# A change to a kernel

A Trainium2 kernel in raw Bass. Each change is traced through the code before it is run; then its result is given, and at the end why.

## The inputs

From the reference program:

~~~python
D_MODEL = 1024
BATCH = 1
SEQ = 512
DEPTH = 2
N_MIXERS = 2
N_CONV_LAYERS = (DEPTH + N_MIXERS - 1) // N_MIXERS
N_ATTN_LAYERS = DEPTH // N_MIXERS
NORM_EPS = 1e-6
CONV_WIDTH = 3
HEAD_DIM = 64
HEADS_PER_GROUP = D_MODEL // HEAD_DIM
DILATED_GROUPS = ((128, 1), (512, 4), (2048, 16))
N_ATTN_GROUPS = len(DILATED_GROUPS)
QKV_WIDTH = N_ATTN_GROUPS * 3 * HEADS_PER_GROUP * HEAD_DIM
ROPE_THETA = 10000.0
N_EXPERT_GROUPS = 4
EXPERTS_PER_GROUP = 4
N_EXPERTS = N_EXPERT_GROUPS * EXPERTS_PER_GROUP
FINE_TOP_K = 2
EXPERT_FF = D_MODEL // 2
kernel_name = "hybrid_shortconv_dilated_attn_hmoe"
_drawn_inputs = setup_inputs
def setup_inputs(seed: int = 0) -> dict:
    key = jax.random.key(seed)
    ks = jax.random.split(key, 20)
    f32 = jnp.float32
    nrm = lambda k, shape, s: jax.random.normal(k, shape, f32) * s
    d_s = D_MODEL ** -0.5
    return {
        "x": nrm(ks[0], (BATCH, SEQ, D_MODEL), 1.0),
        "positions": jnp.broadcast_to(jnp.arange(SEQ, dtype=jnp.int32), (BATCH, SEQ)),
        "norm_mix": 1.0 + nrm(ks[1], (DEPTH, D_MODEL), 0.05),
        "norm_ffn": 1.0 + nrm(ks[2], (DEPTH, D_MODEL), 0.05),
        "norm_final": 1.0 + nrm(ks[3], (D_MODEL,), 0.05),
        "conv_w_in": nrm(ks[4], (N_CONV_LAYERS, D_MODEL, 3 * D_MODEL), d_s),
        "conv_w": nrm(ks[5], (N_CONV_LAYERS, CONV_WIDTH, D_MODEL), CONV_WIDTH ** -0.5),
        "conv_w_out": nrm(ks[6], (N_CONV_LAYERS, D_MODEL, D_MODEL), d_s),
        "attn_w_qkv": nrm(ks[7], (N_ATTN_LAYERS, D_MODEL, QKV_WIDTH), d_s),
        "attn_w_o": nrm(ks[8], (N_ATTN_LAYERS, D_MODEL, D_MODEL), d_s),
        "w_coarse": nrm(ks[9], (DEPTH, D_MODEL, N_EXPERT_GROUPS), d_s),
        "b_coarse": nrm(ks[10], (DEPTH, N_EXPERT_GROUPS), 0.01),
        "w_fine": nrm(ks[11], (DEPTH, N_EXPERT_GROUPS, D_MODEL, EXPERTS_PER_GROUP), d_s),
        "b_fine": nrm(ks[12], (DEPTH, N_EXPERT_GROUPS, EXPERTS_PER_GROUP), 0.01),
        "w_gate": nrm(ks[13], (DEPTH, N_EXPERTS, D_MODEL, EXPERT_FF), d_s),
        "w_up": nrm(ks[14], (DEPTH, N_EXPERTS, D_MODEL, EXPERT_FF), d_s),
        "w_down": nrm(ks[15], (DEPTH, N_EXPERTS, EXPERT_FF, D_MODEL), EXPERT_FF ** -0.5),
    }
def setup_inputs(seed=0):
    import zlib
    import numpy as np
    out = dict(_drawn_inputs(seed))
    spreads = {}
    factors = {'b_coarse': 6.709, 'b_fine': 3.953}
    for name, (base, spread) in spreads.items():
        noise = np.random.default_rng([zlib.crc32(name.encode()), seed]).standard_normal(out[name].shape)
        drawn = base * np.exp(spread * noise) if base else spread * noise
        out[name] = __import__('jax').numpy.asarray(drawn.astype(out[name].dtype))
    for name, factor in factors.items():
        out[name] = (out[name] * factor).astype(out[name].dtype)
    return out
~~~

## The kernel

This version passes the check below. Parts that the changes do not touch are left out, as marked.

~~~python
from contextlib import ExitStack
import numpy as np
import concourse.bass as bass
from concourse import mybir
ALU = mybir.AluOpType
ACT = mybir.ActivationFunctionType
AX = mybir.AxisListType
F = mybir.dt.float32
FR = mybir.dt.float32r
BF = mybir.dt.bfloat16
I32 = mybir.dt.int32
P = 128
D = 1024
S = 512
NT = S // P
KD = D // P
FF = 512
KF = FF // P
NG, NPG = 4, 4
NE = NG * NPG
HD = 64
NATT = 3
KB = 1024
EPS = 1e-6
NEG = -1e30
CAND = NE * NT
MAX_ITEMS = NE + 2 * S // P
MIN_ITEMS = NE
ITEM_COLS = 32
KEYS = S + 2 * P
# ... lines 31 to 35 left out
def build(nc, x, positions, norm_mix, norm_ffn, norm_final, conv_w_in, conv_w, conv_w_out, attn_w_qkv,
# ... lines 37 to 52 left out
    with ExitStack() as ctx:
        base = -(-nc.sbuf_base // 64) * 64
        def at(name, shape, dt, off):
            return nc.alloc_sbuf_tensor_at(name, shape, dt, offset=base + int(off))
        A, B = 0, 16 * KB
        C = B + 32 * KB
        DR = C + 32 * KB
        E = DR + 24 * KB
        FG = E + int(72.25 * KB)
# ... lines 62 to 65 left out
        xT_hi_all = at("xT_hi_all", [P, KD, S], FR, B)
        xT_lo_all = at("xT_lo_all", [P, KD, S], FR, B + 16 * KB)
# ... lines 68 to 85 left out
        hn = [at(f"hn{i}", [P, D], F, FG + 4 * KB * i) for i in range(2)]
        gain = at("gain", [P, D], F, FG + 8 * KB)
# ... lines 88 to 97 left out
        def temp(name, shape, dt=F):
            n = 4 * int(np.prod(shape[1:]))
            t = at(name, shape, dt, rt_off[0])
            rt_off[0] += -(-n // 32) * 32
            assert rt_off[0] <= E + int(56.25 * KB)
            return t
        g_off = [G]
        def keep(name, shape, dt=F):
            n = (2 if dt == BF else 4) * int(np.prod(shape[1:]))
            t = at(name, shape, dt, g_off[0])
# ... lines 108 to 125 stand in the diff
        rstd = keep("rstd", [P, NT])
        neghalf = keep("neghalf", [P, 1])
# ... lines 128 to 130 left out
        gates = keep("gates", [P, 2, NT])
# ... lines 132 to 134 left out
        dest_col = keep("dest_col", [P, 1], I32)
        items = keep("items", [1, ITEM_COLS + 2], I32)
# ... lines 137 to 143 stand in the diff
        def start_temp(name, shape, dt=F):
            t = at(name, shape, dt, s_off[0])
            s_off[0] += -(-4 * int(np.prod(shape[1:])) // 32) * 32
            return t
# ... lines 148 to 155 left out
        row_i = start_temp("row_i", [P, 1], I32)
        row_m = start_temp("row_m", [P, 1], I32)
# ... lines 158 to 190 stand in the diff
        ps = ctx.enter_context(nc.psum_tensor("ps", [P, 8, 512], F))
        def sem(name):
            return ctx.enter_context(nc.semaphore(name))
        gain_in = sem("gain_in")
        x_in = [sem(f"x_in{r}") for r in range(NT)]
        sp_passed, pool_passed, dve_passed = sem("sp_passed"), sem("pool_passed"), sem("dve_passed")
        pos_in, conv_in = sem("pos_in"), sem("conv_in")
        router_in = sem("router_in")
# ... lines 199 to 204 left out
        ssq_ready, rstd_ready, hn_ready, h_ready = sem("ssq_ready"), sem("rstd_ready"), sem("hn_ready"), sem("h_ready")
        x_turned, x_hi, x_lo = sem("x_turned"), sem("x_hi"), sem("x_lo")
# ... lines 207 to 211 left out
        hn_stored = [sem(f"hn_stored{i}") for i in range(2)]
        out_stored = [sem(f"out_stored{i}") for i in range(2)]
        rope_in, rope_added, qk_turned, qkT_ready, v_ready = (
            sem("rope_in"), sem("rope_added"), sem("qk_turned"), sem("qkT_ready"), sem("v_ready"))
        pads_cleared = sem("pads_cleared")
        q_padded, inverted, scaled = sem("q_padded"), sem("inverted"), sem("scaled")
        scored, masked, expd, p_turned, pt_a, pt_b, pv_done, o_stored = (
# ... lines 219 to 224 stand in the diff
            sem("pos_done"), sem("onehots"), sem("list_step"), sem("valid_ready"),
            sem("rank_done"), sem("item_oh_ready"), sem("items_done"))
        routed = sem("routed")
        M = []
        for l in range(2):
            M.append({k: sem(f"m{l}_{k}") for k in (
# ... lines 231 to 255 left out
        def _(sp):
# ... lines 257 to 276 left out
            def later_weights(l):
                with sp.Fori(0, NE - 2) as i:
                    gate_up(l, i + 1, 4, i)
# ... lines 280 to 286 stand in the diff
                    down(l, expert(i), 8, i)
                down(l, expert(later), 4, later)
            def y_back(l):
                later = later_items(sp)
                sp.wait_ge(M[l]["ystored"], later * 16 + 16)
                sp.sem_inc(sp_passed, 1)
# ... lines 293 to 296 left out
            def qkv_unit(j, rev, chunk):
                col = (chunk % NATT) * (3 * D) + (chunk // NATT) * 512 + (j % 6 // 2) * D
                dense(U_QKV + j, rev, w_qkv_v[:, 4 * (j % 2):4 * (j % 2) + 4, bass.ds(col, 512)])
# ... lines 300 to 309 stand in the diff
            for r in range(NT):
                sp.dma_start(h[:, r, :], x_v[:, r, :]).then_inc(x_in[r], 16)
                if r == 0:
# ... lines 313 to 323 stand in the diff
                dense(U_OUT + j, 0, w_out_v[:, 4 * (j % 2):4 * (j % 2) + 4, 512 * (j // 2):512 * (j // 2) + 512])
            def store_rows(first):
                for r in range(NT):
                    sp.wait_ge(hn_ready, first + r + 1)
                    sp.dma_start(hn_dram[r * P:(r + 1) * P, :], hn[r % 2][:, :]).then_inc(hn_stored[r % 2], 16)
            sp.wait_ge(mix_lo, 8)
# ... lines 330 to 364 left out
        def _(pool):
            steps = [0]
            def after(ins):
                steps[0] += 1
                ins.then_inc(pool_step, 1)
                pool.wait_ge(pool_step, steps[0])
            def rstd_tile(first, r):
                pool.wait_ge(ssq_ready, first + r + 1)
                after(pool.tensor_scalar(msq[:, r:r + 1], ssq[:, r:r + 1], 1.0 / D, EPS, ALU.mult, ALU.add))
                pool.tensor_tensor(rstd[:, r:r + 1], msq[:, r:r + 1], neghalf[:, :], ALU.pow).then_inc(rstd_ready, 1)
            def rstd_tiles(first):
                for r in range(NT):
                    rstd_tile(first, r)
# ... lines 378 to 394 stand in the diff
            pool.iota(dest_id[:, :, :], pattern=[[S, 2], [P, NT]], base=-2 * S, channel_multiplier=1, allow_small_or_imprecise_dtypes=True)
            pool.iota(cand_c[:, :], pattern=[[0, 1]], base=0, channel_multiplier=1, allow_small_or_imprecise_dtypes=True)
            pool.iota(row_i[:, :], pattern=[[0, 1]], base=0, channel_multiplier=1)
            pool.iota(dil0[:, :, :], pattern=[[0, 32], [1, 4]], base=0, channel_multiplier=0,
                      allow_small_or_imprecise_dtypes=True).then_inc(consts_ready, 1)
            rstd_tiles(0)
            after(pool.memset(mask[:, :, :], 0.0))
            for r in range(NT):
# ... lines 403 to 405 left out
                after(pool.affine_select(out=win, in_=win, compare_op=ALU.is_ge, fill=NEG, base=P - r,
                                         pattern=[[1, NT], [4, P]], channel_multiplier=-4))
                last = pool.affine_select(out=mask[:, r, S:S + P], in_=mask[:, r, S:S + P], compare_op=ALU.is_ge,
                                          fill=NEG, base=0, pattern=[[-1, P]], channel_multiplier=1)
            pool.wait_ge(rows_ready, 1)
            for r in range(NT):
                last = pool.affine_select(out=mask[:, r, S + P:KEYS], in_=dil[:, :, :].rearrange("p b q -> p (b q)"),
                                          compare_op=ALU.is_ge, fill=NEG, base=0, pattern=[[-1, P]],
                                          channel_multiplier=1)
# ... lines 415 to 421 stand in the diff
                for stored in hn_stored:
# ... lines 423 to 456 left out
            def rope_sum(g4):
                for r in range(NT):
                    pool.wait_ge(rope_in, g4 + r + 1)
# ... lines 460 to 466 stand in the diff
                with pool.Fori(0, NATT) as g:
# ... lines 468 to 471 left out
                pool.wait_ge(qkT_ready, s * 24 + 24 + 4)
# ... lines 473 to 479 stand in the diff
        def _(act):
            def hi(uc, rev=0):
                act.wait_ge(raw_in[uc % RAW], rev * 32 + (uc // RAW + 1) * 16)
                act.wait_ge(unit_done, rev * 6 + uc + 1)
                act.activation(W_hi[uc % SPLIT][:, :, :], raw[uc % RAW][:, :, :], ACT.Copy).then_inc(split_hi, 1)
            def square(r, first, ready, count):
                act.wait_ge(ready, count)
                if first + r:
                    act.wait_ge(ssq_ready, first + r)
                act.activation(square_out[:, :], h[:, r, :], ACT.Square,
                               accum_out=ssq[:, r:r + 1]).then_inc(ssq_ready, 1)
            def turn_hi(stage, r):
                act.wait_ge(x_turned, 4 * min(stage, 3) + r + 1)
                act.activation(xT_hi_all[:, :, r * P:(r + 1) * P],
                               ps[:, 2 * r:2 * r + 2, :].rearrange("p a (k n) -> p (a k) n", n=P), ACT.Copy
                               ).then_inc(x_hi, 1)
            def squares_and_turn(stage, first, ready):
                for r in range(NT):
                    if r == NT - 1:
                        turn_hi(stage, 0)
                    square(r, first, *ready(r))
                for r in range(1, NT):
# ... lines 502 to 507 stand in the diff
                act.wait_ge(s["done"], rev * 6 + c + 1)
                act.activation(MW_hi[c % MSPLIT][:, :, :], m_raw[c % MRAW][:, :, :], ACT.Copy).then_inc(s["hi"], 1)
# ... lines 510 to 569 left out
            with act.Fori(0, 2) as c:
                for q in range(3):
                    hi(2 * q + 2, c)
                    for b in range(4):
                        if q == 0:
                            wait_in_block(act, c, 0, b)
                            act.activation(c_gate[:, b, :], ps[:, b, :], ACT.Copy).then_inc(c_ready, 1)
                        if q == 2:
                            act.wait_ge(gated, c * 4 + b + 1 + 4)
                            act.activation(mixT_hi[:, bass.ds(c * 4 + b, 1), :].rearrange("p a n -> p (a n)"),
                                           conv_o[:, b, :], ACT.Copy).then_inc(mix_hi, 1)
# ... lines 581 to 587 stand in the diff
            hi(U_QKV + 1)
            squares_and_turn(2, 8, lambda r: (h_ready, 4 + r + 1))
            def softmax_exp(w, s32):
                act.wait_ge(masked, s32 + w + 1 + 2)
                act.activation(prob[w % 2][:, :], prob[w % 2][:, :], ACT.Exp, bias=neg_max[:, w:w + 1],
                               scale=-1.0, accum_out=denom[:, w:w + 1]).then_inc(expd, 1)
# ... lines 594 to 636 left out
            for j in range(4):
                act.activation(xT_hi_all[:, 2 * j:2 * j + 2, :].rearrange("p a n -> p (a n)"), out_blocks(j), ACT.Copy
# ... lines 639 to 645 stand in the diff
                square(r, 16, h_ready, 12 + r + 1)
        @block.vector
        def _(dve):
            steps = [0]
            def after(ins):
                steps[0] += 1
                ins.then_inc(dve_step, 1)
                dve.wait_ge(dve_step, steps[0])
# ... lines 654 to 686 left out
            def turn_lo(stage, r):
                dve.wait_ge(x_hi, 4 * stage + r + 1)
                sl = slice(r * P, (r + 1) * P)
                dve.tensor_tensor(xT_lo_all[:, :, sl],
                                  ps[:, 2 * r:2 * r + 2, :].rearrange("p a (k n) -> p (a k) n", n=P),
                                  xT_hi_all[:, :, sl].bitcast(F), ALU.subtract).then_inc(x_lo, 1)
            def norm_and_turn(k, first, stage, made):
                for r in range(made, NT):
                    norm_row(k, first, r)
                    if r == NT - 1 and stage == 0:
                        lo(0)
                    if r >= 1:
# ... lines 699 to 799 stand in the diff
                dve.tensor_tensor(MW_lo[c % MSPLIT][:, :, :], m_raw[c % MRAW][:, :, :],
                                  MW_hi[c % MSPLIT][:, :, :].bitcast(F), ALU.subtract).then_inc(s["lo"], 1)
# ... lines 802 to 885 left out
            after(dve.tensor_scalar(row_m[:, :], row_i[:, :], 3, None, ALU.bitwise_and))
# ... lines 887 to 900 stand in the diff
                def link(ins, k):
                    ins.then_inc(dve_step, 1)
                    dve.wait_ge(dve_step, c * (4 * conv_chain) + (base_step + k + 1))
                for q in range(3):
# ... lines 905 to 929 left out
                    if q == 2:
                        for b in range(4):
# ... lines 932 to 934 left out
                            dve.tensor_tensor(dst, conv_o[:, b, :], src, ALU.subtract).then_inc(mix_lo, 1)
                    lo(2 * q + 3, c)
# ... lines 937 to 948 stand in the diff
            combine(0, 2, 8)
            router_split(1)
# ... lines 951 to 997 left out
            for j in range(4):
                dve.wait_ge(x_hi, 12 + j + 1)
                dve.tensor_tensor(xT_lo_all[:, 2 * j:2 * j + 2, :].rearrange("p a n -> p (a n)"), out_blocks(j),
                                  xT_hi_all[:, 2 * j:2 * j + 2, :].rearrange("p a n -> p (a n)").bitcast(F),
                                  ALU.subtract).then_inc(x_lo, 1)
            lo(54)
# ... lines 1004 to 1014 stand in the diff
        def _(pe):
            def turn_rows(first):
                for r in range(NT):
                    pe.wait_ge(hn_ready, first + r + 1)
                    for k in range(KD):
                        rows = hn[r % 2][:, k * P:(k + 1) * P]
                        ins = pe.transpose(ps[:, 2 * r + k // 4, (k % 4) * P:(k % 4 + 1) * P], rows, ident[:, :])
                    ins.then_inc(x_turned, 1)
            def project(u0, xh, xl, split, halves):
                for c in range(2):
                    for kh in range(2):
# ... lines 1026 to 1029 left out
                        for r in range(NT):
# ... lines 1031 to 1033 left out
                                              W_lo[u % 2][:, k, :], kh == 0 and k == 0, kh == 1 and k == 3)
                            if kh == 1 and r < NT - 1:
# ... lines 1036 to 1076 stand in the diff
                xl = xT_lo_all[:, 0:2, :].rearrange("p a (k n) -> p (a k) n", n=P)
                ah, al = (t[:, 2, :].rearrange("p (k n) -> p k n", n=P) for t in (xT_hi_all, xT_lo_all))
# ... lines 1079 to 1142 left out
            with pe.Fori(0, 2) as c:
                for q in range(3):
                    for kh in range(2):
                        uc = 2 * q + kh
                        pe.wait_ge(split_lo, c * 6 + RAW + uc + 1)
                        for b in range(4):
# ... lines 1149 to 1154 left out
                                              kh == 0 and k == 0, kh == 1 and k == 3)
                            if kh == 1 and b < 3:
# ... lines 1157 to 1163 stand in the diff
            pe.sem_inc(v_ready, 4)
            pe.sem_inc(rope_added, 2)
# ... lines 1166 to 1172 left out
            with pe.Fori(0, 2) as s:
# ... lines 1174 to 1231 left out
                for w in range(32):
# ... lines 1233 to 1239 left out
                    for n in range(6):
                        ins = pe.transpose(ps[:, 4 + n // 4, (n % 4) * P:(n % 4 + 1) * P],
                                           prob[w % 2][:, n * P:(n + 1) * P], ident[:, :])
# ... lines 1243 to 1249 stand in the diff
        "attn_w_o", "w_coarse", "b_coarse", "w_fine", "b_fine", "w_gate", "w_up", "w_down"]
def kernel(**inputs):
# ... lines 1252 to 1263 left out
~~~

## The check

Each version is built for the chip and then run in the instruction-level simulator with its race detector on. The run must end, and the outputs must be finite and agree with the reference within bounds. A version can fail by a data race, a semaphore race, a deadlock, NaN or inf, wrong values, a read of memory that it has not written, or a refusal by the build. The simulator fills memory that was never written with NaN and refuses most reads of bytes that still belong to an earlier tile.

## Change 1, to the kernel above

~~~diff
--- before.py
+++ after.py
@@ -108,18 +108,23 @@
             g_off[0] += -(-n // 32) * 32
             return t
         ident = keep("ident", [P, P])
-        below = keep("below", [P, P])
-        ones = keep("ones", [P, P])
+        ones_r = keep("ones_r", [P, P], FR)
+        ones = ones_r[:, :].bitcast(F)
         iota_f = keep("iota_f", [P, P])
         mask = keep("mask", [P, NT, KEYS], BF)
         cos_t = keep("cos_t", [P, NT, HD])
         sin_t = keep("sin_t", [P, NT, HD])
-        conv_rows = keep("conv_rows", [24, P])
         conv_c = keep("conv_c", [P, 24])
         wc_raw = keep("wc_raw", [P, KD, NG])
         wf_raw = keep("wf_raw", [P, NG, KD, NPG])
         wr2 = keep("wr2", [P, KD, 40], FR)
         wr = keep("wr", [P, KD, 20])
+        gain_p = keep("gain_p", [P, KD])
+        fold = keep("fold", [40, 20])
+        below_r = keep("below_r", [P, P], FR)
+        tie = keep("tie", [P, 16])
+        cand_at = keep("cand_at", [P, CAND])
+        earlier = keep("earlier", [CAND, CAND])
         bias_r = keep("bias_r", [P, 20])
         ssq = keep("ssq", [P, NT])
         msq = keep("msq", [P, NT])
@@ -137,7 +142,6 @@
         dest_id = keep("dest_id", [P, 2, NT])
         cand_j = keep("cand_j", [P, 1])
         cand_c = keep("cand_c", [P, 1])
-        rank4 = keep("rank4", [P, 4])
         exp512 = keep("exp512", [P, NE])
         assert base + g_off[0] <= nc.sbuf_usable_end, (base + g_off[0], nc.sbuf_usable_end)
         s_off = [E + int(56.25 * KB)]
@@ -158,33 +162,31 @@
         row_mf = start_temp("row_mf", [P, 1])
         dil = start_temp("dil", [P, 32, 4])
         dil0 = start_temp("dil0", [P, 32, 4])
-        lgT = at("lgT", [40, S], F, FG + 12 * KB)
+        below = start_temp("below", [P, P])
+        conv_rows = start_temp("conv_rows", [24, P])
+        cand_key = start_temp("cand_key", [P, CAND])
+        own_key = start_temp("own_key", [P, 1])
+        lgT = at("lgT", [40, S], F, E + int(48.25 * KB))
         lg = temp("lg", [P, NT, 20])
-        m1 = temp("m1", [P, NT])
-        m2 = temp("m2", [P, NT])
+        beats = at("beats", [P, NT * 5, 4, 4], F, FG + 12 * KB)
+        place = temp("place", [P, NT, 5, 4])
+        best = temp("best", [P, NT, 5])
         t4 = temp("t4", [P, NT, NG])
         oh_g = temp("oh_g", [P, NT, NG])
-        t16 = temp("t16", [P, NT, NG, NPG])
-        fsel = temp("fsel", [P, NT, NPG])
-        o1 = temp("o1", [P, NT, NPG])
-        o2 = temp("o2", [P, NT, NPG])
-        e1 = temp("e1", [P, NT, NG, NPG])
-        e2 = temp("e2", [P, NT, NG, NPG])
-        used = temp("used", [P, NT, NE])
+        e12 = temp("e12", [P, 2, NT, NE])
+        apart = temp("apart", [P, NT, NE])
+        used = temp("used", [P, NT, NE], FR)
+        slot_base = temp("slot_base", [P, NT, NE])
         row_count = temp("row_count", [P, NE])
-        row_counts = temp("row_counts", [P, NT, NE])
+        row_counts = temp("row_counts", [P, NE, NT], FR)
         ptop = temp("ptop", [P, NT])
         ex = temp("ex", [P, NT])
         rs = temp("rs", [P, NT])
-        slot_f = temp("slot_f", [P, 2, NT])
         slot_i = temp("slot_i", [P, 2, NT], I32)
         lane_i = temp("lane_i", [P, 2, NT], I32)
-        blk_i = temp("blk_i", [P, 2, NT], I32)
-        exp_i = temp("exp_i", [P, 2, NT], I32)
-        lane_f = temp("lane_f", [P, 2, NT])
         cand_f = temp("cand_f", [P, 2, NT])
-        lane_oh = [at(f"lane_oh{i}", [P, P], FR, FG + 14 * KB + 512 * i) for i in range(2)]
-        blk_oh = [temp(f"blk_oh{i}", [P, CAND], FR) for i in range(2)]
+        lane_oh = at("lane_oh", [P, 2, NT, P], FR, B + 28 * KB)
+        blk_oh = at("blk_oh", [P, 2, NT, CAND], FR, B + 26 * KB)
         valid = temp("valid", [P, 1])
         item_oh = temp("item_oh", [CAND, ITEM_COLS + 1])
         item_v = temp("item_v", [CAND, 1])
@@ -219,6 +221,7 @@
             sem("scored"), sem("masked"), sem("expd"), sem("p_turned"), sem("pt_a"), sem("pt_b"),
             sem("pv_done"), sem("o_stored"))
         logits_copied, logits_turned = sem("logits_copied"), sem("logits_turned")
+        row_scaled = sem("row_scaled")
         wr_ready, logits_done, ex_in, ex_out, used_ready = (
             sem("wr_ready"), sem("logits_done"), sem("ex_in"), sem("ex_out"), sem("used_ready"))
         pos_done, onehots, list_step, valid_ready, rank_done, item_oh_ready, items_done = (
@@ -280,7 +283,7 @@
                     down(l, i, 8, i)
                 sp.wait_ge(routed, 2 * l + 2)
                 def expert(i):
-                    return sp.value_load(items[0:1, bass.ds(i, 1)], min_val=0, max_val=CAND - 1) % NE
+                    return sp.value_load(items[0:1, bass.ds(i, 1)], min_val=0, max_val=CAND - 1) // NPG
                 later = later_items(sp)
                 with sp.Fori(NE - 2, later) as i:
                     gate_up(l, expert(i + 1), 4, i)
@@ -300,10 +303,12 @@
             def norm_gain(k):
                 sp.dma_start(gain[:, :], gains[k].to_broadcast([P, D])).then_inc(gain_in, 16)
             def router_weights(l):
-                sp.dma_start(wc_raw[:, :, :], w_coarse[l].rearrange("(p k) g -> p k g", k=KD)).then_inc(router_in, 16)
+                sp.dma_start(wc_raw[:, :, :], w_coarse[l].rearrange("(k p) g -> p k g", p=P)).then_inc(router_in, 16)
                 for g in range(NG):
-                    sp.dma_start(wf_raw[:, g, :, :], w_fine[l, g].rearrange("(p k) e -> p k e", k=KD)
+                    sp.dma_start(wf_raw[:, g, :, :], w_fine[l, g].rearrange("(k p) e -> p k e", p=P)
                                  ).then_inc(router_in, 16)
+                sp.dma_start(gain_p[:, :], norm_ffn[l].rearrange("(k p) -> p k", p=P),
+                             allow_slow_non_contiguous=True).then_inc(router_in, 16)
                 sp.dma_start(bias_r[:, 0:NG], b_coarse[l:l + 1, :].to_broadcast([P, NG])).then_inc(router_in, 16)
                 sp.dma_start(bias_r[:, NG:NG + NE], b_fine[l].rearrange("(o g) e -> o (g e)", o=1)
                              .to_broadcast([P, NE])).then_inc(router_in, 16)
@@ -313,11 +318,11 @@
                     norm_gain(0)
             sp.dma_start(pos_i[:, :], pos_v).then_inc(pos_in, 16)
             sp.dma_start(conv_rows[:, :], conv_w.rearrange("l t (j p) -> (l t j) p", p=P)).then_inc(conv_in, 16)
-            router_weights(0)
             with sp.Fori(0, 2) as c:
                 for q, col in enumerate((D, 2 * D, 0)):
                     for kh in range(2):
                         dense(2 * q + kh, c, w_in_v[:, 4 * kh:4 * kh + 4, bass.ds(c * 512 + col, 512)])
+            router_weights(0)
             sp.wait_ge(hn_ready, 4)
             norm_gain(1)
             for j in range(4):
@@ -378,17 +383,28 @@
             after(pool.memset(ident[:, :], 0.0))
             after(pool.affine_select(out=ident[:, :], in_=ident[:, :], compare_op=ALU.not_equal, fill=1.0, base=0,
                                      pattern=[[-1, P]], channel_multiplier=1))
-            pool.memset(ones[:, :], 1.0)
+            after(pool.memset(ones[:, :], 1.0))
+            pool.tensor_copy(ones_r[:, :], ones[:, :])
             after(pool.memset(neghalf[:, :], -0.5))
             after(pool.affine_select(out=below[:, :], in_=ones[:, :], compare_op=ALU.is_gt, fill=0.0, base=0,
                                      pattern=[[1, P]], channel_multiplier=-1))
+            after(pool.tensor_copy(below_r[:, :], below[:, :]))
             inv = (np.float32(ROPE_THETA) ** (-np.arange(0, HD, 2, dtype=np.float32) / np.float32(HD))).astype(np.float32)
             for j in range(32):
                 last = pool.memset(inv_f[:, j:j + 1], float(inv[j]))
             last.then_inc(consts_ready, 1)
             pool.memset(u_pad[:, :, :, 0:1], 0.0)
-            for j in range(4):
-                pool.memset(rank4[:, j:j + 1], float(4 - j))
+            after(pool.memset(tie[:, :], 1.1754944e-38))
+            for j in range(1, 4):
+                pool.memset(tie[:, 4 * j:5 * j], 0.0)
+            after(pool.memset(fold[:, :], 0.0))
+            for j in range(2):
+                after(pool.affine_select(out=fold[:, :], in_=fold[:, :], compare_op=ALU.not_equal, fill=1.0,
+                                         base=-20 * j, pattern=[[-1, 20]], channel_multiplier=1))
+            pool.iota(cand_at[:, :], pattern=[[P, CAND]], base=0, channel_multiplier=0,
+                      allow_small_or_imprecise_dtypes=True)
+            pool.iota(cand_key[:, :], pattern=[[1, NE], [NE, NT]], base=0, channel_multiplier=0,
+                      allow_small_or_imprecise_dtypes=True)
             for e in range(NE):
                 pool.memset(exp512[:, e:e + 1], float(S * e))
             pool.iota(iota_f[:, :], pattern=[[1, P]], base=0, channel_multiplier=0, allow_small_or_imprecise_dtypes=True)
@@ -415,7 +431,7 @@
             last.then_inc(consts_ready, 1)
             def moe_rows(l):
                 s = M[l]
-                pool.wait_ge(x_lo, (8, 20)[l])
+                pool.wait_ge(logits_turned, 4 * l + 4)
                 pool.memset(x_rows[:, :], 0.0).then_inc(s["cleared"], 1)
                 pool.wait_ge(s["cleared"], 1)
                 pool.wait_ge(routed, 2 * l + 2)
@@ -460,7 +476,22 @@
                     pool.wait_ge(qk_turned, g4 + r + 1)
                     pool.tensor_tensor(qk_rot[:, r, :], rope_a[r % 2][:, :], rope_b[r % 2][:, :], ALU.add
                                        ).then_inc(rope_added, 1)
-            rstd_tiles(4)
+            def gain_row(first, r):
+                pool.wait_ge(row_scaled, first // 2 + r - 1)
+                row = hn[r % 2][:, :].rearrange("p (k q) -> p k q", k=KD)
+                pool.tensor_tensor(row, row, gain[:, :].rearrange("p (q k) -> p k q", k=KD), ALU.mult
+                                   ).then_inc(hn_ready, 1)
+            def router_rows(k, first):
+                pool.wait_ge(gain_in, 16 * (k + 1))
+                rstd_tile(first, 0)
+                rstd_tile(first, 1)
+                gain_row(first, 0)
+                rstd_tile(first, 2)
+                gain_row(first, 1)
+                rstd_tile(first, 3)
+                gain_row(first, 2)
+                gain_row(first, 3)
+            router_rows(1, 4)
             moe_rows(0)
             rstd_tiles(8)
             with pool.Fori(0, 2) as s:
@@ -473,7 +504,7 @@
                 pool.sem_inc(pool_passed, 1)
                 pool.memset(q_pad[0][HD:P, :, :], 0.0)
                 pool.memset(q_pad[1][0:HD, :, :], 0.0).then_inc(pads_cleared, 1)
-            rstd_tiles(12)
+            router_rows(3, 12)
             moe_rows(1)
             rstd_tiles(16)
         @block.scalar
@@ -502,6 +533,25 @@
                     if stage == 0 and r == 2:
                         hi(0)
                     turn_hi(stage, r)
+            def scale_row(l, r):
+                act.wait_ge(rstd_ready, 8 * l + 4 + r + 1)
+                if r >= 2:
+                    act.wait_ge(hn_stored[r % 2], 32 * l + 16)
+                act.activation(hn[r % 2][:, :].rearrange("p (k q) -> p k q", k=KD),
+                               h[:, r, :].rearrange("p (q k) -> p k q", k=KD), ACT.Copy, scale=rstd[:, r:r + 1]
+                               ).then_inc(row_scaled, 1)
+            def router_rows(l, stage):
+                first = 8 * l + 4
+                square(0, first, h_ready, 8 * l + 1)
+                square(1, first, h_ready, 8 * l + 2)
+                scale_row(l, 0)
+                square(2, first, h_ready, 8 * l + 3)
+                scale_row(l, 1)
+                for r in range(NT):
+                    turn_hi(stage, r)
+                square(3, first, h_ready, 8 * l + 4)
+                scale_row(l, 2)
+                scale_row(l, 3)
             def m_hi(l, c, rev):
                 s = M[l]
                 act.wait_ge(s["raw_in"][c % MRAW], rev * 16 + (c // MRAW + 1) * 16)
@@ -581,7 +631,7 @@
                     hi(2 * q + 3, c)
             hi(14)
             hi(15)
-            squares_and_turn(1, 4, lambda r: (h_ready, r + 1))
+            router_rows(0, 1)
             experts_begin(0)
             experts(0)
             hi(U_QKV)
@@ -639,7 +689,7 @@
                                ).then_inc(x_hi, 1)
             hi(54)
             hi(55)
-            squares_and_turn(4, 12, lambda r: (h_ready, 8 + r + 1))
+            router_rows(1, 4)
             experts_begin(1)
             experts(1)
             for r in range(NT):
@@ -699,101 +749,107 @@
                         turn_lo(stage, r - 1)
                 turn_lo(stage, NT - 1)
             def router_split(l):
-                dve.wait_ge(router_in, 16 * 7 * (l + 1))
-                dve.tensor_copy(wr[:, :, 0:NG], wc_raw[:, :, :])
-                after(dve.tensor_copy(wr[:, :, NG:20].rearrange("p k (g e) -> p k g e", g=NG),
-                                      wf_raw[:, :, :, :].rearrange("p g k e -> p k g e")))
+                dve.wait_ge(router_in, 16 * 8 * (l + 1))
+                dve.tensor_tensor(wr[:, :, 0:NG], wc_raw[:, :, :], gain_p[:, :].unsqueeze(2).to_broadcast([P, KD, NG]),
+                                  ALU.mult)
+                for g in range(NG):
+                    last = dve.tensor_tensor(wr[:, :, NG + NPG * g:NG + NPG * (g + 1)], wf_raw[:, g, :, :],
+                                             gain_p[:, :].unsqueeze(2).to_broadcast([P, KD, NPG]), ALU.mult)
+                after(last)
                 after(dve.tensor_copy(wr2[:, :, 0:20], wr[:, :, :]))
                 dve.tensor_tensor(wr2[:, :, 20:40], wr[:, :, :], wr2[:, :, 0:20].bitcast(F), ALU.subtract
                                   ).then_inc(wr_ready, 1)
             def bc(ap, n):
                 return ap.unsqueeze(len(ap.shape)).to_broadcast(list(ap.shape) + [n])
-            def first_max(o, vals, mx):
-                after(dve.tensor_reduce(mx[:, :], vals, AX.X, ALU.max))
-                after(dve.tensor_tensor(o, vals, bc(mx[:, :], 4), ALU.is_equal))
-                after(dve.tensor_tensor(o, o, rank4[:, :].unsqueeze(1).to_broadcast([P, NT, 4]), ALU.mult))
-                after(dve.tensor_reduce(rs[:, :], o, AX.X, ALU.max))
-                after(dve.tensor_tensor(o, o, bc(rs[:, :], 4), ALU.is_equal))
-            def route(l):
-                dve.wait_ge(logits_done, l + 1)
-                dve.tensor_copy(lgT[:, :], ps[0:40, 6, :]).then_inc(logits_copied, 1)
-                dve.wait_ge(logits_turned, l + 1)
-                parts = ps[:, 4, 0:40 * NT].rearrange("p (r n) -> p r n", r=NT)
-                after(dve.tensor_tensor(lg[:, :, :], parts[:, :, 20:40],
-                                        bias_r[:, :].unsqueeze(1).to_broadcast([P, NT, 20]), ALU.add))
-                after(dve.tensor_tensor(lg[:, :, :], parts[:, :, 0:20], lg[:, :, :], ALU.add))
-                coarse = lg[:, :, 0:NG]
-                first_max(oh_g[:, :, :], coarse, m1)
-                dve.tensor_tensor(t4[:, :, :], coarse, bc(m1[:, :], 4), ALU.subtract).then_inc(ex_in, 1)
-                after(dve.tensor_tensor(t16[:, :, :, :], lg[:, :, NG:20].rearrange("p r (g e) -> p r g e", g=NG),
-                                        bc(oh_g[:, :, :], NPG), ALU.mult))
-                after(dve.tensor_reduce(fsel[:, :, :], t16[:, :, :, :].rearrange("p r g e -> p r e g"), AX.X, ALU.add))
-                first_max(o1[:, :, :], fsel[:, :, :], m1)
-                after(dve.scalar_tensor_tensor(out=fsel[:, :, :], in0=o1[:, :, :], scalar=NEG, in1=fsel[:, :, :],
-                                               op0=ALU.mult, op1=ALU.add))
-                first_max(o2[:, :, :], fsel[:, :, :], m2)
-                dve.wait_ge(ex_out, 2 * l + 1)
-                dve.tensor_tensor(ex[:, :], m2[:, :], m1[:, :], ALU.subtract).then_inc(ex_in, 1)
-                after(dve.tensor_reduce(rs[:, :], t4[:, :, :], AX.X, ALU.add))
-                after(dve.reciprocal(ptop[:, :], rs[:, :]))
-                for o, ee in ((o1, e1), (o2, e2)):
-                    last = dve.tensor_tensor(ee[:, :, :, :], bc(oh_g[:, :, :], NPG),
-                                             o[:, :, :].unsqueeze(2).to_broadcast([P, NT, NG, NPG]), ALU.mult)
-                after(last)
-                dve.tensor_tensor(used[:, :, :], e1[:, :, :, :].rearrange("p r g e -> p r (g e)"),
-                                  e2[:, :, :, :].rearrange("p r g e -> p r (g e)"), ALU.add).then_inc(used_ready, 1)
+            def logits_copy(l, r):
+                dve.wait_ge(logits_done, 4 * l + r + 1)
+                dve.tensor_copy(lgT[:, r * P:(r + 1) * P], ps[0:40, 2 * r, 0:P]).then_inc(logits_copied, 1)
+            def logits_scale(l, r):
+                dve.wait_ge(rstd_ready, 8 * l + 4 + r + 1)
+                dve.wait_ge(logits_turned, 4 * l + r + 1)
+                return dve.scalar_tensor_tensor(out=lg[:, r, :], in0=ps[:, 2 * r + 1, 0:20],
+                                                scalar=rstd[:, r:r + 1], in1=bias_r[:, :], op0=ALU.mult, op1=ALU.add)
+            def route(l, stage):
+                for r in range(NT):
+                    turn_lo(stage, r)
+                for r in range(3):
+                    logits_copy(l, r)
+                logits_scale(l, 0)
+                logits_scale(l, 1)
+                logits_copy(l, 3)
+                logits_scale(l, 2)
+                after(logits_scale(l, 3))
+                fours = lg[:, :, :].rearrange("p r (g e) -> p (r g) e", e=4)
+                fine = lg[:, :, NG:20].rearrange("p r (g e) -> p r g e", g=NG)
+                places = place[:, :, :, :].rearrange("p r g e -> p (r g) e")
+                after(dve.tensor_tensor(beats[:, :, :, :], fours.unsqueeze(2).to_broadcast([P, NT * 5, 4, 4]),
+                                        bc(fours, 4), ALU.subtract))
+                after(dve.tensor_tensor(beats[:, :, :, :].rearrange("p n i j -> p n (i j)"),
+                                        beats[:, :, :, :].rearrange("p n i j -> p n (i j)"),
+                                        tie[:, :].unsqueeze(1).to_broadcast([P, NT * 5, 16]), ALU.is_ge))
+                after(dve.tensor_reduce(places, beats[:, :, :, :], AX.X, ALU.add))
+                after(dve.tensor_scalar(oh_g[:, :, :], place[:, :, 0, :], 0.0, None, ALU.is_equal))
+                def pick(o, level, op):
+                    return dve.scalar_tensor_tensor(out=o.rearrange("p r (g e) -> p r g e", g=NG), in0=place[:, :, 1:5, :],
+                                                    scalar=level, in1=bc(oh_g[:, :, :], NPG), op0=op, op1=ALU.mult)
+                pick(used[:, :, :], 2.0, ALU.is_lt).then_inc(used_ready, 1)
                 dve.wait_ge(used_ready, 2 * l + 1)
-                after(dve.tensor_reduce(row_count[:, :], used[:, :, :].rearrange("p r e -> p e r"), AX.X, ALU.add))
-                dve.tensor_copy(row_counts[:, :, :], row_count[:, :].unsqueeze(1).to_broadcast([P, NT, NE])
-                                ).then_inc(used_ready, 1)
-                dve.wait_ge(ex_out, 2 * l + 2)
-                after(dve.tensor_scalar(rs[:, :], ex[:, :], 1.0, None, ALU.add))
-                after(dve.reciprocal(rs[:, :], rs[:, :]))
-                after(dve.tensor_tensor(gates[:, 0, :], ptop[:, :], rs[:, :], ALU.mult))
-                after(dve.tensor_tensor(gates[:, 1, :], gates[:, 0, :], ex[:, :], ALU.mult))
+                after(dve.tensor_reduce(row_count[:, :], used[:, :, :].bitcast(F).rearrange("p r e -> p e r"), AX.X,
+                                        ALU.add))
+                dve.tensor_copy(row_counts[:, :, :], bc(row_count[:, :], NT)).then_inc(used_ready, 1)
+                pick(e12[:, 0], 0.0, ALU.is_equal)
+                after(pick(e12[:, 1], 1.0, ALU.is_equal))
+                after(dve.tensor_tensor(apart[:, :, :], e12[:, 1], e12[:, 0], ALU.subtract))
                 dve.wait_ge(pos_done, l + 1)
-                after(dve.tensor_tensor(used[:, :, :], ps[:, 5, 0:64].rearrange("p (r e) -> p r e", r=NT),
+                after(dve.tensor_tensor(slot_base[:, :, :], ps[:, 5, 0:64].rearrange("p (r e) -> p r e", r=NT),
                                         exp512[:, :].unsqueeze(1).to_broadcast([P, NT, NE]), ALU.add))
-                for c, ee in enumerate((e1, e2)):
-                    ev = ee[:, :, :, :].rearrange("p r g e -> p r (g e)")
-                    after(dve.tensor_tensor(ev, ev, used[:, :, :], ALU.mult))
-                    last = dve.tensor_reduce(slot_f[:, c, :], ev, AX.X, ALU.add)
-                after(last)
-                after(dve.tensor_copy(slot_i[:, :, :], slot_f[:, :, :]))
-                dve.tensor_scalar(lane_i[:, :, :], slot_i[:, :, :], P - 1, None, ALU.bitwise_and)
-                dve.tensor_scalar(exp_i[:, :, :], slot_i[:, :, :], 9, None, ALU.arith_shift_right)
-                after(dve.tensor_scalar(blk_i[:, :, :], slot_i[:, :, :], 7, NT - 1, ALU.arith_shift_right,
-                                        ALU.bitwise_and))
-                dve.tensor_copy(lane_f[:, :, :], lane_i[:, :, :])
-                dve.tensor_copy(slot_f[:, :, :], exp_i[:, :, :])
-                after(dve.tensor_copy(cand_f[:, :, :], blk_i[:, :, :]))
-                after(dve.scalar_tensor_tensor(out=cand_f[:, :, :], in0=cand_f[:, :, :], scalar=float(NE),
-                                               in1=slot_f[:, :, :], op0=ALU.mult, op1=ALU.add))
+                after(dve.tensor_tensor(e12[:, :, :, :], e12[:, :, :, :],
+                                        slot_base[:, :, :].unsqueeze(1).to_broadcast([P, 2, NT, NE]), ALU.mult))
+                after(dve.tensor_reduce(cand_f[:, :, :], e12[:, :, :, :], AX.X, ALU.add))
+                after(dve.tensor_copy(slot_i[:, :, :], cand_f[:, :, :]))
+                after(dve.tensor_scalar(lane_i[:, :, :], slot_i[:, :, :], P - 1, None, ALU.bitwise_and))
                 dve.tensor_scalar(valid[0:CAND, :], ps[0:CAND, 6, 0:1], cand_j[0:CAND, :], None, ALU.is_gt
                                   ).then_inc(valid_ready, 1)
-                for n in range(8):
-                    r, c = n // 2, n % 2
-                    if n == 4:
+                after(dve.tensor_tensor(cand_f[:, :, :], cand_f[:, :, :], lane_i[:, :, :], ALU.subtract))
+                for c in range(2):
+                    dve.tensor_tensor(lane_oh[:, c], iota_f[:, :].unsqueeze(1).to_broadcast([P, NT, P]),
+                                      bc(lane_i[:, c], P), ALU.is_equal)
+                    after(dve.tensor_tensor(blk_oh[:, c], cand_at[:, :].unsqueeze(1).to_broadcast([P, NT, CAND]),
+                                            bc(cand_f[:, c], CAND), ALU.is_equal))
+                    dve.tensor_tensor(blk_oh[:, c], blk_oh[:, c].bitcast(F), bc(dest_id[:, c], CAND), ALU.mult
+                                      ).then_inc(onehots, 1)
+                    if c == 0:
                         dve.wait_ge(rank_done, l + 1)
                         dve.wait_ge(valid_ready, l + 1)
                         after(dve.tensor_copy(item_v[:, :], ps[0:CAND, 7, 0:1]))
                         dve.tensor_scalar(item_oh[:, 0:ITEM_COLS], iota_f[0:CAND, 0:ITEM_COLS], item_v[:, :],
                                           valid[0:CAND, :], ALU.is_equal, ALU.mult).then_inc(item_oh_ready, 1)
-                    if n >= 2:
-                        dve.wait_ge(list_step, 8 * l + n - 1)
-                    dve.tensor_scalar(lane_oh[n % 2][:, :], iota_f[:, :], lane_f[:, c, r:r + 1], None, ALU.is_equal)
-                    dve.tensor_scalar(blk_oh[n % 2][:, :], iota_f[:, 0:CAND], cand_f[:, c, r:r + 1],
-                                      dest_id[:, c, r:r + 1], ALU.is_equal, ALU.mult).then_inc(onehots, 1)
                 dve.wait_ge(items_done, l + 1)
                 dve.tensor_scalar(items[:, ITEM_COLS:ITEM_COLS + 1], ps[0:1, 6, 64 + ITEM_COLS:65 + ITEM_COLS],
                                   -1.0, None, ALU.add)
                 dve.tensor_scalar(items[:, ITEM_COLS + 1:], ps[0:1, 6, 64 + ITEM_COLS:65 + ITEM_COLS],
                                   -2.0, None, ALU.add)
                 dve.tensor_copy(items[:, 0:ITEM_COLS], ps[0:1, 6, 64:64 + ITEM_COLS]).then_inc(routed, 1)
-                dve.wait_ge(list_step, 8 * l + 8)
+                dve.wait_ge(list_step, l + 1)
                 after(dve.tensor_scalar(dest_list[:, :], ps[:, 5, 128:128 + CAND], float(2 * S), None, ALU.add))
                 dve.tensor_scalar(tok_list[:, :], dest_list[:, :], 2 * S + S - 1, None, ALU.bitwise_and
                                   ).then_inc(routed, 1)
+                after(dve.tensor_reduce(best[:, :, :].rearrange("p r g -> p (r g)"), fours, AX.X, ALU.max))
+                dve.tensor_tensor(t4[:, :, :], lg[:, :, 0:NG], bc(best[:, :, 0], 4), ALU.subtract).then_inc(ex_in, 1)
+                after(dve.tensor_tensor(apart[:, :, :].rearrange("p r (g e) -> p r g e", g=NG),
+                                        apart[:, :, :].rearrange("p r (g e) -> p r g e", g=NG), fine, ALU.mult))
+                dve.tensor_reduce(ex[:, :], apart[:, :, :], AX.X, ALU.add).then_inc(ex_in, 1)
+                m_lo(l, 0, 0)
+                m_lo(l, 1, 0)
+                m_lo(l, 2, 0)
+                dve.wait_ge(ex_out, 2 * l + 1)
+                after(dve.tensor_reduce(rs[:, :], t4[:, :, :], AX.X, ALU.add))
+                after(dve.reciprocal(ptop[:, :], rs[:, :]))
+                dve.wait_ge(ex_out, 2 * l + 2)
+                after(dve.tensor_scalar(rs[:, :], ex[:, :], 1.0, None, ALU.add))
+                after(dve.reciprocal(rs[:, :], rs[:, :]))
+                after(dve.tensor_tensor(gates[:, 0, :], ptop[:, :], rs[:, :], ALU.mult))
+                after(dve.tensor_tensor(gates[:, 1, :], gates[:, 0, :], ex[:, :], ALU.mult))
             def m_lo(l, c, rev):
                 s = M[l]
                 dve.wait_ge(s["hi"], rev * 6 + c + 1)
@@ -887,14 +943,16 @@
             after(dve.tensor_copy(row_mf[:, :], row_m[:, :]))
             after(dve.tensor_scalar(dil0[:, :, :], dil0[:, :, :], row_mf[:, :], None, ALU.is_equal))
             dve.tensor_scalar(dil[:, :, :], dil0[:, :, :], -NEG, NEG, ALU.mult, ALU.add).then_inc(rows_ready, 1)
-            after(dve.tensor_scalar(row_m[:, :], row_i[:, :], 4, None, ALU.arith_shift_right))
+            dve.tensor_scalar(cand_j[:, :], row_mf[:, :], float(P), -0.5, ALU.mult, ALU.add)
+            after(dve.tensor_scalar(row_m[:, :], row_i[:, :], 2, None, ALU.arith_shift_right))
+            after(dve.tensor_scalar(own_key[:, :], row_mf[:, :], float(NE), None, ALU.mult))
             after(dve.tensor_copy(row_mf[:, :], row_m[:, :]))
-            dve.tensor_scalar(cand_j[:, :], row_mf[:, :], float(P), -0.5, ALU.mult, ALU.add)
+            after(dve.tensor_tensor(own_key[:, :], own_key[:, :], row_mf[:, :], ALU.add))
+            after(dve.tensor_scalar(earlier[:, :], cand_key[0:CAND, :], own_key[0:CAND, :], None, ALU.is_gt))
             dve.wait_ge(trig_done, 1)
             for half, sign in ((0, -1.0), (32, 1.0)):
                 dve.tensor_copy(cos_t[:, :, half:half + 32], trig[:, 1])
                 after(dve.tensor_scalar(sin_t[:, :, half:half + 32], trig[:, 0], sign, None, ALU.mult))
-            router_split(0)
             base_step = steps[0]
             conv_chain = 5
             with dve.Fori(0, 2) as c:
@@ -937,12 +995,9 @@
             steps[0] = base_step + 2 * 4 * conv_chain
             lo(14)
             lo(15)
+            router_split(0)
             residual_add(0, U_OUT)
-            norm_and_turn(1, 4, 1, 0)
-            for c in range(2):
-                m_lo(0, c, 0)
-            route(0)
-            m_lo(0, 2, 0)
+            route(0, 1)
             experts(0)
             lo(U_QKV)
             lo(U_QKV + 1)
@@ -1004,11 +1059,7 @@
             lo(55)
             dve.wait_ge(h_back, 16)
             residual_add(1, U_O)
-            norm_and_turn(3, 12, 4, 0)
-            for c in range(2):
-                m_lo(1, c, 0)
-            route(1)
-            m_lo(1, 2, 0)
+            route(1, 4)
             experts(1)
             combine(1, 4, 16)
         @block.tensor
@@ -1036,41 +1087,57 @@
                                 ins.then_inc(proj_done, 1)
                         ins.then_inc(unit_done, 1)
             def router(l):
+                for r in range(NT):
+                    pe.wait_ge(h_ready, 8 * l + r + 1)
+                    for k in range(KD):
+                        ins = pe.transpose(ps[:, 2 * r + k // 4, (k % 4) * P:(k % 4 + 1) * P],
+                                           h[:, r, k * P:(k + 1) * P], ident[:, :])
+                    ins.then_inc(x_turned, 1)
                 pe.wait_ge(wr_ready, l + 1)
-                pe.wait_ge(x_lo, (4 if l == 0 else 16) + 4)
-                for k in range(KD):
-                    for n, xt in enumerate((xT_hi_all, xT_lo_all)):
-                        ins = pe.matmul(ps[0:40, 6, :], wr2[:, k, :], xt[:, k, :], start=(k == 0 and n == 0),
-                                        stop=(k == KD - 1 and n == 1))
-                ins.then_inc(logits_done, 1)
-                pe.wait_ge(logits_copied, l + 1)
-                for r in range(NT):
-                    ins = pe.transpose(ps[:, 4, 40 * r:40 * r + 40], lgT[:, r * P:(r + 1) * P], ident[0:40, 0:40])
-                ins.then_inc(logits_turned, 1)
+                def logits(r):
+                    pe.wait_ge(x_lo, (4 if l == 0 else 16) + r + 1)
+                    for k in range(KD):
+                        for n, xt in enumerate((xT_hi_all, xT_lo_all)):
+                            ins = pe.matmul(ps[0:40, 2 * r, 0:P], wr2[:, k, :], xt[:, k, r * P:(r + 1) * P],
+                                            start=(k == 0 and n == 0), stop=(k == KD - 1 and n == 1))
+                    ins.then_inc(logits_done, 1)
+                def turn_logits(r):
+                    pe.wait_ge(logits_copied, 4 * l + r + 1)
+                    pe.matmul(ps[:, 2 * r + 1, 0:20], lgT[:, r * P:(r + 1) * P], fold[:, :], start=True, stop=True
+                              ).then_inc(logits_turned, 1)
+                logits(0)
+                logits(1)
+                logits(2)
+                turn_logits(0)
+                turn_logits(1)
+                logits(3)
+                turn_logits(2)
+                turn_logits(3)
                 pe.wait_ge(used_ready, 2 * l + 1)
-                pe.matmul(ps[:, 5, 0:NT * NE], below[:, :], used[:, :, :].rearrange("p r e -> p (r e)"), start=True,
+                pe.matmul(ps[:, 5, 0:NT * NE], below_r[:, :], used[:, :, :].rearrange("p r e -> p (r e)"), start=True,
                           stop=False)
                 for q in range(NT - 1):
-                    pe.matmul(ps[:, 5, NE * (q + 1):NT * NE], ones[:, :],
+                    pe.matmul(ps[:, 5, NE * (q + 1):NT * NE], ones_r[:, :],
                               used[:, q, :].unsqueeze(1).to_broadcast([P, NT - 1 - q, NE]), start=False,
                               stop=(q == NT - 2))
                 pe.wait_ge(used_ready, 2 * l + 2)
-                pe.matmul(ps[0:CAND, 6, 0:1], row_counts[:, :, :].rearrange("p j e -> p (j e)"), ones[:, 0:1],
+                pe.matmul(ps[0:CAND, 6, 0:2], row_counts[:, :, :].rearrange("p e j -> p (e j)"), ones_r[:, 0:2],
                           start=True, stop=True).then_inc(pos_done, 1)
                 pe.wait_ge(valid_ready, l + 1)
-                pe.matmul(ps[0:CAND, 7, 0:1], below[0:CAND, 0:CAND], valid[0:CAND, :], start=True, stop=True
+                pe.matmul(ps[0:CAND, 7, 0:1], earlier[:, :], valid[0:CAND, :], start=True, stop=True
                           ).then_inc(rank_done, 1)
-                for n in range(8):
-                    if n == 4:
+                for c in range(2):
+                    pe.wait_ge(onehots, 2 * l + c + 1)
+                    for r in range(NT):
+                        ins = pe.matmul(ps[:, 5, 128:128 + CAND], lane_oh[:, c, r, :], blk_oh[:, c, r, :],
+                                        start=(c + r == 0), stop=(c == 1 and r == NT - 1))
+                    if c == 0:
                         pe.wait_ge(item_oh_ready, l + 1)
                         pe.matmul(ps[0:1, 6, 64:64 + ITEM_COLS], cand_c[0:CAND, :], item_oh[:, 0:ITEM_COLS],
                                   start=True, stop=True)
                         pe.matmul(ps[0:1, 6, 64 + ITEM_COLS:65 + ITEM_COLS], valid[0:CAND, :], ones[0:CAND, 0:1],
                                   start=True, stop=True).then_inc(items_done, 1)
-                    pe.wait_ge(onehots, 8 * l + n + 1)
-                    ins = pe.matmul(ps[:, 5, 128:128 + CAND], lane_oh[n % 2][:, :], blk_oh[n % 2][:, :],
-                                    start=(n == 0), stop=(n == 7))
-                    ins.then_inc(list_step, 1)
+                ins.then_inc(list_step, 1)
             def experts(l):
                 s = M[l]
                 xh = xT_hi_all[:, 0:2, :].rearrange("p a (k n) -> p (a k) n", n=P)
@@ -1157,7 +1224,6 @@
                                 ins.then_inc(block_done, 1)
                         ins.then_inc(unit_done, 1)
             project(U_OUT, mixT_hi, mixT_lo, mix_lo, (5, 8))
-            turn_rows(4)
             router(0)
             experts(0)
             turn_rows(8)
@@ -1243,7 +1309,6 @@
                     ins.then_inc(p_turned, 1)
                 weighted(31)
             project(U_O, xT_hi_all, xT_lo_all, x_lo, (14, 16))
-            turn_rows(12)
             router(1)
             experts(1)
 _INS = ["x", "positions", "norm_mix", "norm_ffn", "norm_final", "conv_w_in", "conv_w", "conv_w_out", "attn_w_qkv",
~~~

### Trace

1. Hunks in order.
 - Allocation: `ones` becomes a view of `ones_r`; `below` and `conv_rows` move to start temps; new keeps `gain_p`, `fold`, `below_r`, `tie`, `cand_at`, `earlier`. `lgT` goes to E+48.25 KB, `beats` to FG+12 KB, `lane_oh`/`blk_oh` into B+26..32 KB.
 - New semaphore `row_scaled`.
 - SP: expert is item `// NPG`, router weights use `(k p)` order, one more DMA, and layer 0's router load moves later.
 - Pool: new constants, `router_rows`, a changed wait in `moe_rows`.
 - ACT: `scale_row`, `router_rows`.
 - DVE: gain folded into `wr`, a new `route`, new `earlier`.
 - PE: `router` transposes `h`; logits are made per row; `turn_rows(4)` and `turn_rows(12)` are removed.

2. Space. Keeps lose 512+512+32 bytes and gain 32+96+512+64+256+256, net +160; the total cannot be formed. Temps shrink from about 3104 to 2880 bytes. Start temps grow 1312 bytes. The neighbours of E+48.25 KB and the start of `rt_off` are left out.

3. `router_in`: one `wc_raw`, four `wf_raw`, one `gain_p` and two bias loads make 8, matching `16 * 8 * (l + 1)`. SP issues `router_weights(0)` after the conv loads; DVE asks for it after `lo(15)`, so neither waits on the other in a circle. Transposing block k of raw `h` puts feature 128k+p on partition p, and `(k p)` matches for weights and gain.

4. Does `hn` keep its old permuted layout? `scale_row` maps `p (q k) -> p k q` into `p (k q)`, and `gain_row` permutes gain alike. It does.

5. Row pipeline, layer 0. ACT: squares 0 and 1, `scale_row` 0 (`rstd_ready` 5), square 2, scale 1, four `turn_hi`, square 3, scales 2 and 3. Pool: rstd 0 and 1, `gain_row` 0 waits `row_scaled` 4//2+0-1 = 1, rstd 2, gain 1 waits 2, rstd 3, gains 2 and 3 wait 3 and 4. Scale 2 waits `hn_stored[0]` 16, the store of row 0, which follows `hn_ready` 5. Layer 1: `row_scaled` 5..8, `hn_stored` 48 after 32 from layer 0. No cycle appears.

6. Can two writers of `hn_ready` confuse a wait? Pool's fifth increment follows `gain_in` 32, and SP issues `norm_gain(1)` only after `hn_ready` 4. DVE's stage 2 rows follow the experts, which need the stored rows. Hence the counts stay ordered. ACT's first write to `hn[0]` follows its own waits on `x_turned` 4, so PE's old reads are over.

7. PSUM at the start of `router`. PE waits `h_ready` 8l+r+1, then writes banks 2r and 2r+1. The bank lines of `project` are left out; its loop is c outside, r inside, so with bank 4c+r, row 0 reuses banks 0,1 after all of c=0 was read, and row 2 reuses 4,5 after rows 0,1 of c=1. Nothing printed contradicts this.

8. Logits. `logits(r)` writes bank 2r after `x_lo` 4+r+1, which follows both ACT and DVE reads of that pair. `turn_logits(r)` writes bank 2r+1. PE order is 0,1,2, turns 0,1, logits 3, turns 2,3; DVE copies 0,1,2, scales 0,1, copies 3, scales 2,3. Each wait has its increment earlier. `logits_done`, `logits_copied` and `logits_turned` rise 4 per layer, as indexed. `fold` has ones at p = q and p = q+20, summing the hi and lo columns.

9. Later banks. Position counts take bank 5 only after `used_ready`, behind DVE's read of row 2's bank 5. Bank 6 columns 0:2 follow `logits_copy(3)`; bank 7 follows `logits_scale(3)`. The list group starts once at c+r = 0; the Trainium skill's PSUM page says that clears the bank's bits, but DVE has read columns 0:64 by then, and no position group remains open. Items in bank 6 start after `valid` was read.

10. Ranking. `beats[i,j]` is v[j]-v[i]. `tie[4j:5j]` zeroes 4:5, 8:10 and 12:15, exactly j<i, so an equal earlier entry wins; the diagonal needs 0 >= 1.17e-38 and fails. `place` is therefore a rank with first-index ties. `used` takes places below 2; `e12` takes 0 and 1.

11. Candidates. Slot minus lane is 512e+128b = 128(4e+b), matched against `cand_at` = 128m. `row_counts` is `p e j`, `cand_j` uses p&3, and `own_key` is 16(p&3)+(p>>2), against `cand_key` e+16b. The first 16 items are block 0 of each expert, since a count of 0 exceeds -0.5. The item divided by 4 is the expert. Pool's reading of `items` is left out. `row_mf` is overwritten only after the earlier DVE reads of it, with waits between.

12. One-hots in `xT_lo_all` k=5..7: DVE writes them after waiting `logits_turned` 4, when PE has finished every logits read. `onehots` counts 2 per layer, `list_step` 1. PE goes valid, rank, list c=0, items, list c=1; DVE gives onehots 1, then `item_oh_ready`, then onehots 2. This chain completes. `routed` 2l+2 comes after `list_step`, so experts cannot overwrite the one-hots through that path.

13. Does moving the gates behind `m_lo(2)` stall? Both `ex_in` increments precede the three `m_lo`, so ACT is not held by DVE wherever its hidden exps sit. The old order also ran `m_lo(2)` before `experts`, so it needs no expert work. `ex` becomes second minus first, because `apart` is formed before `e12` is multiplied. `gates` is read by unseen code; `combine` comes later on DVE.

14. Pool's `x_rows` memset moves to `logits_turned` 4l+4, later than `x_lo`, and Pool has already waited for every `ssq_ready` and `row_scaled`.

15. Operands. fp32r tiles are each written by a copy or arithmetic op under that dtype: `ones_r`, `below_r`, `used`, `row_counts`, `lane_oh`, `blk_oh`. Patterns have at most three free dims. GPSIMD touches no PSUM. `logits_scale` has one PSUM tensor. `lane_i` in int32 beside fp32 is converted, as the Trainium skill's Vector page states of integer operands. `scale=rstd[...]` is a per-partition pointer, which the ScalarE page allows. The `allow_slow_non_contiguous` keyword is the builder's and cannot be verified.

16. Weighing: no fault was traced. The riskiest access is the one-hot tile over `xT_lo_all`, closed by `dve.wait_ge(logits_turned, 4 * l + r + 1)`; the unseen neighbours of `lgT` and `beats` hold the remaining doubt, a data race being the likeliest form. The forecast is a pass.

Verdict before the run: it passes the check (chance of passing: 75 in 100).

### Result

The version passed the check. It also gave the right result on a Trainium2 chip.

## Why change 1 passed

A near version read memory that it had not written, or went out of bounds:

~~~text
RuntimeError: Attempt to read data for sbuf tensor gain_87 (id: 44) accessed memory that's potentially conflicting with
  - beats_155 (line 56, 
~~~

From that version to this one:

~~~diff
--- before.py
+++ after.py
@@ -169,5 +169,5 @@
         lgT = at("lgT", [40, S], F, E + int(48.25 * KB))
         lg = temp("lg", [P, NT, 20])
-        beats = at("beats", [P, NT * 5, 4, 4], F, FG + 8 * KB)
+        beats = at("beats", [P, NT * 5, 4, 4], F, FG + 12 * KB)
         place = temp("place", [P, NT, 5, 4])
         best = temp("best", [P, NT, 5])
~~~

The place that broke in the near version was the scratch buffer `beats`. `gain` is `[P, D]` fp32 at `FG + 8 * KB`, so it fills 4 KB and ends at `FG + 12 * KB`. `beats` takes 20·4·4·4 = 1280 bytes, and `beats = at("beats", [P, NT * 5, 4, 4], F, FG + 12 * KB)` starts exactly at that end. The near version put it at `FG + 8 * KB`, on the first 1280 bytes of `gain`; its message names a read of `gain` conflicting with `beats`.

The change makes this overlap matter because Pool now reads `gain` in `gain_row` while DVE routes. The last order DVE has on Pool is `dve.wait_ge(rstd_ready, 8 * l + 4 + r + 1)`, met for row 3 by `rstd_tile(first, 3)`. Pool issues `gain_row(first, 2)` and `gain_row(first, 3)` after that, and no printed wait in `route` holds the `beats` writes behind them. Those reads are likely the ones refused; the printed message does not give the reading instruction. With disjoint bytes no such wait is needed.

The rule, that overlapping bytes which one engine reads and another overwrites need an order, is read off the code; the message names only the conflict of `gain` with `beats`. The run passed in the simulator and, separately, on the chip.

The trace in hindsight. Step 16 decided it, but it called the one-hot tile the riskiest access and left `beats` as a doubt, so the real hazard was not closed. Its "unseen neighbours of `lgT` and `beats`" is false for the lower neighbour of `beats`: `gain` is printed, and 8 + 4 KB ends at `FG + 12 * KB`. Step 6's "Pool's fifth increment" is Pool's first; 5 is the count of `hn_ready`, after four earlier increments.

Steps 4, 7, 11 and 13 leaned on left-out lines: the old row layout, the banks of `project`, Pool's use of `items`, and ACT's exps. The passing runs settle, for this version, the doubt over `lgT` and `beats` and the acceptance of `allow_slow_non_contiguous`.

To carry over. When scratch is placed at a fixed offset and another engine takes over reading a neighbouring buffer, add up both byte ranges, and if they meet, look for a wait that covers the last of those reads.
